# A change to a kernel

A Trainium2 kernel in raw Bass. Each change is traced through the code before it is run; then its result is given, and at the end why.

## The inputs

From the reference program:

~~~python
D_MODEL = 1024
BATCH = 1
SEQ = 1024
DEPTH = 2
A_HEADS = 8
A_HEAD_DIM = 64
A_WIDTH = A_HEADS * A_HEAD_DIM
DILATED_PATTERNS = ((128, 1), (512, 4), (2048, 16))
A_HALF_STEPS = 64
A_BLOCK = 64
REL_BUCKETS = 32
REL_MAX_DISTANCE = 1024
B_HEADS = 4
B_KEY_DIM = 128
B_VAL_DIM = 256
B_K_WIDTH = B_HEADS * B_KEY_DIM
B_V_WIDTH = B_HEADS * B_VAL_DIM
B_GATE_RANK = 16
B_GATE_NORMALIZER = 16.0
C_HEADS = 12
C_HEAD_DIM = 128
C_WIDTH = C_HEADS * C_HEAD_DIM
MIX_WIDTH = A_WIDTH + B_V_WIDTH
AB_IN_WIDTH = 3 * A_WIDTH + 2 * B_K_WIDTH + B_V_WIDTH + 2 * B_GATE_RANK + MIX_WIDTH
C_IN_WIDTH = 5 * C_WIDTH
CHUNK = 32
N_EVEN = (DEPTH + 1) // 2
N_ODD = DEPTH // 2
NORM_EPS = 1e-5
DEEPNORM_ALPHA = (2 * DEPTH) ** 0.25
DEEPNORM_BETA = (8 * DEPTH) ** -0.25
DEPTH_2 = 1
GRID_W = 64
CTX_LEN = 256
CHUNK_2 = 64
CONV_W = 5
POOL_WINDOWS = (2, 4, 8, 16)
POOL_DIM = D_MODEL // 4
POOL_GROUP = POOL_DIM // len(POOL_WINDOWS)
SSD_DIM = 3 * D_MODEL // 8
SSD_HEAD_DIM = 64
EPS = 1e-6
def setup_inputs(seed=0):
    out = dict(first_inputs(seed))
    for name, value in second_inputs(seed + 1).items():
        if name != "x":
            out[name + "_2"] = value
    return out
def setup_inputs(seed=0):
    import zlib
    import numpy as np
    out = dict(_drawn_inputs(seed))
    spreads = {}
    factors = {'gla_gate_up': 2.981,
     'gla_gate_bias': 6.769,
     'gla_norm': 8.0,
     'hgrn_lower_bounds': 8.0,
     'hgrn_norm': 8.0,
     'rel_bias': 8.0,
     'ctx_2': 5.227,
     'c_ctx_2': 7.363,
     'norm1_g_2': 3.071,
     'norm2_g_2': 5.32,
     'pool_scale_2': 6.87,
     'ssd_conv_b_2': 8.0,
     'ssd_d_2': 200.0,
     'ssd_norm_g_2': 5.53,
     'gdn_norm_g_2': 8.0}
    for name, (base, spread) in spreads.items():
        noise = np.random.default_rng([zlib.crc32(name.encode()), seed]).standard_normal(out[name].shape)
        drawn = base * np.exp(spread * noise) if base else spread * noise
        out[name] = __import__('jax').numpy.asarray(drawn.astype(out[name].dtype))
    for name, factor in factors.items():
        out[name] = (out[name] * factor).astype(out[name].dtype)
    return out
~~~

## The kernel

This version passes the check below. Parts that the changes do not touch are left out, as marked.

~~~python
from contextlib import ExitStack
import numpy as np
import concourse.bass as bass
from concourse import mybir
F32 = mybir.dt.float32
I32 = mybir.dt.int32
U32 = mybir.dt.uint32
ALU = mybir.AluOpType
ACT = mybir.ActivationFunctionType
AX_X = mybir.AxisListType.X
P = 128
D = 1024
KB = D // P
SEQ = 1024
BANK = 512
def wait(eng, sem, value):
    if not isinstance(value, int) or value > 0:
        eng.wait_ge(sem, value)
# ... lines 19 to 37 left out
        sb = lambda n, s, d=F32: ctx.enter_context(nc.sbuf_tensor(f"{tag}_{n}", s, d))
        sem = own_semaphores(nc, ctx, tag)
# ... lines 40 to 74 left out
CHANNEL, TOKEN = "channel", "token"
class Job:
    def __init__(self, kind, acts, tokens, weights, col, width, units, dst):
        self.kind, self.acts, self.tokens, self.weights = kind, acts, tokens, weights
        self.col, self.width, self.units, self.dst = col, width, units, dst
        if kind == CHANNEL:
            self.rows = min(width, P)
            self.blocks = width // self.rows
            self.span = min(tokens, BANK)
            self.fills = self.blocks * (tokens // self.span)
            self.staged = self.blocks * tokens
        else:
            self.rows = min(tokens, P)
            tiles = tokens // self.rows
            self.per = min(BANK // width, tiles)
            self.fills = tiles // self.per
            self.staged = tiles * width
def walk(eng, jobs, unit):
    u, f, before = 0, 0, 0
# ... lines 94 to 108 left out
def project(nc, tag, jobs):
    W = max(j.width for j in jobs)
    with ExitStack() as ctx:
        sb = lambda n, s, d=F32: ctx.enter_context(nc.sbuf_tensor(f"{tag}_{n}", s, d))
        sem = own_semaphores(nc, ctx, tag)
# ... lines 114 to 121 left out
        def _(sp):
            def load(job, i, u, f, before, column):
                if u >= 2:
                    sp.wait_ge(filled, 2 * job.fills * i + before)
                src = job.weights.rearrange("(k p) n -> p k n", p=P)[:, :, bass.ds(job.col + column, job.width)]
                sp.dma_start(wbuf[u % 2][:, :, 0:job.width], src).then_inc(w_loaded[u % 2], 16)
# ... lines 128 to 168 left out
        def _(act):
            moves = move(act, 0, lambda o, x: act.activation(o, x, ACT.Copy), act_moved)
            def move_and_store(job, i, u, f, before, column):
# ... lines 172 to 175 left out
                if job.kind == CHANNEL:
                    out = job.dst[bass.ds(column, job.width), :].rearrange("(b p) t -> p b t", p=job.rows)
                    src = stage[u % 2][0:job.rows, 0:job.blocks * job.tokens].rearrange("p (b t) -> p b t", b=job.blocks)
                else:
                    out = job.dst[:, bass.ds(column, job.width)].rearrange("(n p) c -> p n c", p=job.rows)
                    src = stage[u % 2][0:job.rows, 0:job.tokens // job.rows * job.width].rearrange("p (n c) -> p n c", c=job.width)
                act.dma_start(out, src).then_inc(stored[u % 2], 16)
# ... lines 183 to 188 left out
class Background:
    def __init__(self, sb, sem, pbank, jobs, slots, ring, banks, stages, lead=0):
        W = max(j.width for j in jobs)
        self.ring, self.banks, self.stages, self.slots, self.lead = ring, banks, stages, lead + slots, lead
# ... lines 193 to 202 left out
        total = sum(self.count(f) * self.columns(f) for f in range(lead, len(self.fills)))
# ... lines 204 to 233 left out
    def store(self, sp, f):
        u, n = self.fills[f]
        job, c = self.units[u]
        src = self.stage[f % self.stages]
        sp.wait_ge(self.moved, f + 1)
        if job.kind == CHANNEL:
            b, s = n % job.blocks, n // job.blocks * job.span
            at = c * job.width + b * job.rows
            sp.dma_start(job.dst[at:at + job.rows, s:s + job.span], src[0:job.rows, 0:job.span]).then_inc(self.stored[f % self.stages], 16)
        else:
            first, tall = n * job.per * job.rows, job.per * job.rows
            out = job.dst[first:first + tall, c * job.width:(c + 1) * job.width].rearrange("(q p) c -> p q c", p=job.rows)
            sp.dma_start(out, src[0:job.rows, 0:job.per * job.width].rearrange("p (q c) -> p q c", c=job.width)).then_inc(self.stored[f % self.stages], 16)
# ... lines 247 to 282 left out
    def move(self, act, g):
        for f, end in enumerate(self.ended_in):
# ... lines 285 to 289 left out
            act.activation(self.stage[f % self.stages][0:job.rows, 0:m], self.ps[f % self.banks][0:job.rows, 0:m], ACT.Copy).then_inc(self.moved, 1)
# ... lines 291 to 303 left out
def projected_scan(nc, tag, heads, xT, w, bounds, out, gate_out, q_scale):
    PC = P // CH
    POINTS = PC + 1
    PAIRS = POINTS * PC
# ... lines 308 to 341 left out
    for j in range(heads):
        mine = [f for f, (b, _) in enumerate(fills) if blocks[b][5] == j]
# ... lines 344 to 348 left out
    LEAD = 6
    with ExitStack() as ctx:
        sb = lambda n, s, d=F32: ctx.enter_context(nc.sbuf_tensor(f"{tag}_{n}", s, d))
        sem = own_semaphores(nc, ctx, tag)
        pbank = lambda n: ctx.enter_context(nc.psum_tensor(f"{tag}_{n}", [P, BANK], F32))
# ... lines 354 to 386 left out
        ps_a = [pbank("ps_a0"), pbank("ps_a1")]
# ... lines 388 to 405 left out
        def _(sp):
            def load(b):
# ... lines 408 to 410 left out
                src = w.rearrange("(k p) n -> p k n", p=P)[:, :, col:col + width]
                sp.dma_start(ring[:, b % RING, :, 0:width], src).then_inc(w_loaded[b % RING], 16)
# ... lines 413 to 690 left out
        def _(act):
            def move(f):
# ... lines 693 to 703 left out
                elif kind == "v":
                    wait(act, out_done, 2 * TILES * (n - 1))
                    act.activation(v_in[:, n % 2, 2 * part:2 * part + 2, :], bank[:, :].rearrange("p (q c) -> p q c", q=2), ACT.Copy).then_inc(moved, 1)
                else:
                    s = 4 * n + part
                    wait(act, gate_stored[s % GATES], 16 * (s // GATES))
                    act.activation(gstage[:, s % GATES, :, :], bank[:, :].rearrange("p (q c) -> p q c", q=2), ACT.Copy).then_inc(moved, 1)
# ... lines 711 to 724 left out
            def move_keys(h, p):
                act.wait_ge(turned, carried(h, p) + 1)
                wait(act, upd_done, carried(h, max(0, p - 1)))
                act.activation(k_tok[:, p % 2, :, :], ps_a[(TILES * h + p) % 2][:, 0:2 * P].rearrange("p (d c) -> p d c", d=2), ACT.Copy).then_inc(ktok_done, 1)
            def move_out(g):
                act.wait_ge(out_done, g + 1)
                wait(act, stored[g % 2], 32 * (g // 2))
                act.activation(o_stage[:, g % 2, :, :], ps_a[g % 2][:, 2 * P:4 * P].rearrange("p (d c) -> p d c", d=2), ACT.Copy).then_inc(out_moved, 1)
# ... lines 733 to 766 left out
def close_layer(nc, tag, x, x_next, xT_next, o, gate, gain, w_out, ln_gain, ln_bias, V, alpha, attn=None, attn_heads=0):
    WO = o[0].shape[1]
    H = WO // V
    A = attn_heads * 64
# ... lines 771 to 776 left out
    with ExitStack() as ctx:
        sb = lambda n, s, d=F32: ctx.enter_context(nc.sbuf_tensor(f"{tag}_{n}", s, d))
        sem = own_semaphores(nc, ctx, tag)
        pbank = lambda n: ctx.enter_context(nc.psum_tensor(f"{tag}_{n}", [P, BANK], F32))
# ... lines 781 to 809 left out
        summed, squared, gated = sem("summed"), sem("squared"), sem("gated")
# ... lines 811 to 832 left out
        def _(sp):
            def load(i, b):
# ... lines 835 to 838 left out
                if attn is not None:
                    sp.dma_start(parts[:, :, :], attn[:, rows(i, b), :].rearrange("a p n -> p a n")).then_inc(loaded[b], 16)
# ... lines 841 to 844 left out
            for dst, src in ((gains, gain), (lng, ln_gain), (lnb, ln_bias)):
                sp.dma_start(dst[:, :], row_to_all(src, dst.shape[1])).then_inc(vec_loaded, 16)
# ... lines 847 to 860 left out
        def _(pool):
# ... lines 862 to 865 left out
            def front(i, b):
                n = 2 * i + b
                pool.wait_ge(loaded[b], 16 * LOADS * i + 16 * LOADS)
                pool.tensor_tensor(of[:, b, :], of[:, b, :], ob[:, :], ALU.add).then_inc(summed, 1)
# ... lines 870 to 884 left out
        def _(act):
            act.wait_ge(consts, 1)
            def front(i, b):
                n = 2 * i + b
                act.wait_ge(loaded[b], 16 * LOADS * i + 16 * LOADS)
                if attn is not None:
# ... lines 891 to 893 left out
                act.wait_ge(summed, n + 1)
# ... lines 895 to 900 left out
            def move_y(i, b):
                n = 2 * i + b
                for g in range(NB // 4):
                    act.wait_ge(y_turned, 3 * n + g + 1)
                    wait(act, z_made, n)
                    act.activation(yT[:, 4 * g:4 * g + 4, :], ps_y[g][:, :].rearrange("p (j c) -> p j c", j=4), ACT.Copy).then_inc(y_moved, 1)
            def move_x(i, b):
                for h in range(2):
                    act.wait_ge(x_turned, 4 * i + 2 * b + h + 1)
                    act.activation(xT_next[:, 4 * h:4 * h + 4, rows(i, b)],
                                   ps_x[h][:, :].rearrange("p (j c) -> p j c", j=4), ACT.Copy).then_inc(x_moved, 1)
# ... lines 912 to 960 left out
        def _(dve):
            dve.wait_ge(consts, 1)
            def front(i, b):
# ... lines 964 to 967 left out
                if attn is not None:
# ... lines 969 to 1033 left out
AH, AE = 8, 64
# ... lines 1035 to 1037 left out
VEC = 384
VPAD = 256
# ... lines 1040 to 1045 left out
def bucket_constant():
# ... lines 1047 to 1049 left out
    for n, dil in enumerate(DILATIONS):
# ... lines 1051 to 1063 left out
def bias_vectors(nc, tag, rel_bias, buckets, vectors, vpad):
    with ExitStack() as ctx:
        sb = lambda n, s, d=F32: ctx.enter_context(nc.sbuf_tensor(f"{tag}_{n}", s, d))
        sem = own_semaphores(nc, ctx, tag)
# ... lines 1068 to 1074 left out
        def _(sp):
# ... lines 1076 to 1078 left out
            for first in (0, VPAD, VPAD + SEQ, VPAD + SEQ + P):
                if first != VPAD:
                    sp.dma_start(vpad[first:first + P, :], zero[:, :]).then_inc(stored, 16)
            sp.dma_start(vpad[P:2 * P, :], zero[:, :]).then_inc(stored, 16)
            sp.wait_ge(moved, 3)
            sp.dma_start(vectors, vec[:, :]).then_inc(stored, 16)
# ... lines 1085 to 1088 left out
            dve.memset(rb[REL_BUCKETS:REL_BUCKETS + 1, :], 1.0).then_inc(zeroed, 1)
            for n in range(3):
                dve.wait_ge(made, n + 1)
                dve.tensor_scalar(vec[:, n * VEC:(n + 1) * VEC], ps[n][0:AH, 0:VEC], 8.0, None, ALU.mult).then_inc(moved, 1)
        @block.tensor
        def _(pe):
            pe.wait_ge(loaded, 32)
# ... lines 1096 to 1106 stand in the diff
        pbank = lambda n: ctx.enter_context(nc.psum_tensor(f"{tag}_{n}", [P, BANK], F32))
        q = sb("q", [P, 2, SEQ])
        k = sb("k", [P, 2, KP])
        v = sb("v", [P, 2, 9 + 12 + 8, P])
        tab = sb("tab", [P, 2, 2, TAB_W])
        ident = sb("ident", [P, P])
# ... lines 1113 to 1116 left out
        stage = sb("stage", [P, ST, PAIR])
        ps_s = [pbank(f"ps_s{h}") for h in range(2)]
        ps_t, ps_o = pbank("ps_t"), pbank("ps_o")
        LOADS = 2 + 6 + 12
        STORES = (1, 4, 1)
        loaded = [sem("loaded0"), sem("loaded1")]
# ... lines 1123 to 1130 stand in the diff
            return 3 + t % 2 if d == 1 else 5
        def wide(d):
            return P if d == 2 else 2 * P
        def queries(tile, d, t, rows):
            if d == 0:
                return tile[rows, t * P:(t + 1) * P]
# ... lines 1137 to 1150 left out
        def _(sp):
            def load(j):
                b = j % 2
                rows = slice(P * j, P * (j + 1))
                sp.dma_start(q[:, b, :], qT[rows, :]).then_inc(loaded[b], 16)
                sp.dma_start(k[:, b, VPAD:VPAD + SEQ], kT[rows, :]).then_inc(loaded[b], 16)
                sp.dma_start(v[:, b, 0:9, :], vpad[VPAD - STEP:VPAD - STEP + 9 * P, rows].rearrange("(j p) c -> p j c", p=P)).then_inc(loaded[b], 16)
                for r in range(4):
                    sp.dma_start(v[:, b, 9 + 3 * r:12 + 3 * r, :],
                                 vpad[:, rows].rearrange("(j p r) c -> r p j c", p=P, r=4)[r]).then_inc(loaded[b], 16)
                sp.dma_start(v[:, b, 21:29, :], vpad[VPAD:VPAD + SEQ, rows].rearrange("(p t) c -> p t c", t=TILES)).then_inc(loaded[b], 16)
                for h in range(2):
                    head = vectors[2 * j + h:2 * j + h + 1, :]
                    for n, (d, c0, c1) in enumerate(TABLES):
                        at = TAB_AT[n] + TAB_WIDTH[n]
                        src = bass.AP(head.tensor, head.offset + d * VEC + VEC - P + 1 - c1, [[1, P], [1, c1 - c0]])
                        sp.dma_start(tab[:, b, h, at - c1:at - c0], src).then_inc(loaded[b], 16)
            def store(j, d):
                cols = slice(PAIR * j, PAIR * (j + 1))
                sp.wait_ge(o_moved, ST * j + TILES * (d + 1))
                mine = stage[:, TILES * d:TILES * (d + 1), :]
                if d == 0:
                    sp.dma_start(attn[d, :, cols].rearrange("(t p) c -> p t c", p=P), mine).then_inc(stored[d], 16)
                elif d == 1:
                    for r in range(4):
                        sp.dma_start(attn[d, :, cols].rearrange("(h p r) c -> r p h c", p=P, r=4)[r],
# ... lines 1177 to 1182 stand in the diff
                    store(j, s // TILES)
                if s == ST - 1 and j + 2 < HEADS:
                    sp.wait_ge(o_made, ST * (j + 1))
                    load(j + 2)
            bg.begin(sp)
# ... lines 1188 to 1202 stand in the diff
        def _(pool):
            make_identity(pool, ident)
            for b in range(2):
# ... lines 1206 to 1211 stand in the diff
        def _(pe):
            def score(g):
                j, s = g // ST, g % ST
                b, d, t = j % 2, s // TILES, s % TILES
                if s == 0:
                    pe.wait_ge(loaded[b], 16 * LOADS * (j // 2 + 1))
# ... lines 1218 to 1223 left out
            def turn(g):
                s = g % ST
# ... lines 1226 to 1232 left out
            def values(g):
                j, s = g // ST, g % ST
                b, d, t = j % 2, s // TILES, s % TILES
                pe.wait_ge(p_moved, g + 1)
                wait(pe, o_moved, g)
                n = wide(d) // P
                for h in range(2):
                    for c in range(n):
# ... lines 1241 to 1246 stand in the diff
            score(0)
            score(1)
            for g in range(HEADS * ST):
                turn(g)
                if g + 2 < HEADS * ST:
# ... lines 1252 to 1257 stand in the diff
        def _(dve):
            def bias(g):
                j, s = g // ST, g % ST
                b, d, t = j % 2, s // TILES, s % TILES
                if s % TILES == 0:
                    wait(dve, stored[d], 16 * STORES[d] * j)
                dve.wait_ge(scored, g + 1)
                wait(dve, p_done, g - 1)
                at = TAB_AT[table_of(d, t)]
                for h in range(2):
                    dve.tensor_tensor_reduce(s_sb[:, s % 2, h, 0:wide(d)], ps_s[h][:, 0:wide(d)],
                                             tab[:, b, h, at:at + wide(d)][:, ::-1], 1.0, -3e38, ALU.add, ALU.max,
# ... lines 1270 to 1275 stand in the diff
            dve.wait_ge(consts, 1)
            for g in range(HEADS * ST):
                if g % ST == 0:
                    dve.wait_ge(loaded[g // ST % 2], 16 * LOADS * (g // ST // 2 + 1))
# ... lines 1280 to 1285 stand in the diff
        def _(act):
            def exps(g):
                s = g % ST
                d = s // TILES
                act.wait_ge(biased, g + 1)
                wait(act, p_turned, g - 1)
                for h in range(2):
                    last = act.activation(p_sb[:, s % 2, h, 0:wide(d)], s_sb[:, s % 2, h, 0:wide(d)], ACT.Exp,
                                          bias=shift[:, s % 2, h:h + 1], scale=0.125, accum_out=stage[:, s, P + 2 + h:P + 3 + h])
                last.then_inc(p_done, 1)
            def move(g):
                s = g % ST
                n = wide(s // TILES) // P
# ... lines 1299 to 1307 stand in the diff
                bg.move(act, LEAD + g)
            move(HEADS * ST - 1)
            bg.move(act, LEAD + HEADS * ST)
EPS2 = 1e-6
CTX = 256
ROWS2 = SEQ + CTX
GRID_W = 64
GRID_H = SEQ // GRID_W
RANK = 16
def low_rank_scan(nc, tag, heads, V, qT, kT, vals, lowT, up, gate_bias, out, g_scale, q_scale, jobs):
    PC = P // CH
    POINTS = PC + 1
    PAIRS = POINTS * PC
# ... lines 1321 to 1323 left out
    LEAD = 4
    C = heads * P
    with ExitStack() as ctx:
        sb = lambda n, s, d=F32: ctx.enter_context(nc.sbuf_tensor(f"{tag}_{n}", s, d))
        sem = own_semaphores(nc, ctx, tag)
        pbank = lambda n: ctx.enter_context(nc.psum_tensor(f"{tag}_{n}", [P, BANK], F32))
# ... lines 1330 to 1352 left out
        bg = Background(sb, sem, pbank, jobs, 3 * STEPS, 3, 3, 3, lead=LEAD)
# ... lines 1354 to 1359 left out
        def _(sp):
            def load_keys(h):
                rows = slice(P * h, P * (h + 1))
                wait(sp, q_done, 2 * h)
                sp.dma_start(q_in[:, :], qT[rows, :]).then_inc(q_loaded, 16)
                wait(sp, k_done, 2 * h)
                sp.dma_start(k_in[:, :], kT[rows, :]).then_inc(k_loaded, 16)
# ... lines 1367 to 1613 left out
        def _(act):
# ... lines 1615 to 1635 left out
            def move_keys(h, p):
                act.wait_ge(turned, carried(h, p) + 1)
                wait(act, upd_done, carried(h, max(0, p - 1)))
                act.activation(k_tok[:, p % 2, :, :], ps_k[:, 0:2 * P].rearrange("p (d c) -> p d c", d=2), ACT.Copy).then_inc(ktok_done, 1)
            def move_out(g):
                act.wait_ge(out_done, g + 1)
                wait(act, stored[g % 2], 32 * (g // 2))
                act.activation(o_stage[:, g % 2, :, :], ps_o[:, 0:2 * V].rearrange("p (d c) -> p d c", d=2), ACT.Copy).then_inc(out_moved, 1)
# ... lines 1644 to 1683 left out
def modulate(nc, tag, x, tokens, gain, ada, ada_bias, row, shift_at, scale_at, hT, hT_cols=None, h=None):
    T = tokens // P
    DEPTH = 4
    with ExitStack() as ctx:
        sb = lambda n, s, d=F32: ctx.enter_context(nc.sbuf_tensor(f"{tag}_{n}", s, d))
        sem = own_semaphores(nc, ctx, tag)
# ... lines 1690 to 1704 left out
        def _(sp):
# ... lines 1706 to 1711 left out
            for n, src in enumerate((gain, ada[row, scale_at:scale_at + D], ada_bias[scale_at:scale_at + D],
                                     ada[row, shift_at:shift_at + D], ada_bias[shift_at:shift_at + D])):
                sp.dma_start(vecs[:, n, :], row_to_all(src, D)).then_inc(vec_loaded, 16)
# ... lines 1715 to 1760 left out
        def _(act):
# ... lines 1762 to 1770 left out
            for t in range(T):
                if t + 1 < T:
                    norm(t + 1)
                for g in range(2):
                    act.wait_ge(turned, 2 * t + g + 1)
                    act.activation(hT[:, 4 * g:4 * g + 4, t * P:(t + 1) * P],
                                   ps[(2 * t + g) % 4][:, :].rearrange("p (j c) -> p j c", j=4), ACT.Copy).then_inc(moved, 1)
# ... lines 1778 to 1790 left out
EDGE = 8
def pool_branch(nc, tag, uT, pool_w, pool_scale, yT):
    G = 64
    WIDE = SEQ + 2 * EDGE
    with ExitStack() as ctx:
        sb = lambda n, s, d=F32: ctx.enter_context(nc.sbuf_tensor(f"{tag}_{n}", s, d))
        sem = own_semaphores(nc, ctx, tag)
        u = sb("u", [P, 2, WIDE])
        sums = [sb(f"s{n}", [P, 2, WIDE]) for n in POOL_WINDOWS]
        ones = sb("ones", [P, 4 * EDGE])
# ... lines 1801 to 1891 left out
CONV_W = CTX_AT + CTX + HALO
def conv_silu(nc, tag, uT, w, bias, tok, chan=None, chan_from=0, jobs=None):
    C = uT.shape[0]
    NT = C // P
    LEAD = 2 if jobs else 0
    with ExitStack() as ctx:
        sb = lambda n, s, d=F32: ctx.enter_context(nc.sbuf_tensor(f"{tag}_{n}", s, d))
        sem = own_semaphores(nc, ctx, tag)
        u = sb("u", [P, 2, CONV_W])
        taps, shift = sb("taps", [P, TAPS, NT]), sb("shift", [P, NT])
        acc, out, stage = sb("acc", [P, 2, CONV_W]), sb("out", [P, 2, CONV_W]), sb("stage", [P, 2, T2, P])
        ident = sb("ident", [P, P])
        pbank = lambda n: ctx.enter_context(nc.psum_tensor(f"{tag}_{n}", [P, BANK], F32))
# ... lines 1905 to 1910 left out
        bg = Background(sb, sem, pbank, jobs, NT, 3, 3, 3, lead=LEAD) if jobs else None
# ... lines 1912 to 1970 left out
        def _(act):
# ... lines 1972 to 1982 left out
            for n in range(NT):
# ... lines 1984 to 1988 left out
                for g, (a, b) in enumerate(GROUPS):
                    act.wait_ge(turned, 3 * n + g + 1)
                    act.activation(stage[:, n % 2, a:b, :], ps[(3 * n + g) % 4][:, 0:(b - a) * P].rearrange("p (t c) -> p t c", c=P),
                                   ACT.Copy).then_inc(moved, 1)
# ... lines 1993 to 2024 left out
def token_decays(nc, tag, dt_raw, dt_bias, a_log, ab, gdn_bias, gdn_a_log, dt, beta, cum, from_start, to_end, whole, logs):
    N = 4 * SH
    with ExitStack() as ctx:
        sb = lambda n, s, d=F32: ctx.enter_context(nc.sbuf_tensor(f"{tag}_{n}", s, d))
        sem = own_semaphores(nc, ctx, tag)
# ... lines 2030 to 2033 left out
        tri, ones = sb("tri", [P, 2, P]), sb("ones", [P, P])
# ... lines 2035 to 2039 left out
        def _(sp):
# ... lines 2041 to 2045 left out
            for dst, src in ((shift[:, 0:2 * SH], dt_bias), (shift[:, 2 * SH:N], gdn_bias), (rate[:, 0:2 * SH], a_log), (rate[:, 2 * SH:N], gdn_a_log)):
                sp.dma_start(dst, row_to_all(flat(src), 2 * SH)).then_inc(loaded, 16)
        @block.gpsimd
        def _(pool):
            decay_masks(pool, tri)
            pool.memset(ones[:, :], 1.0).then_inc(consts, 1)
# ... lines 2052 to 2102 left out
def ssd_scan(nc, tag, tok, chan, z, d_skip, norm_g, dt, cum, from_start, to_end, whole, logs, y_out):
    BC = 2 * N_STATE
    HG = SH // 2 * SE
    with ExitStack() as ctx:
        sb = lambda n, s, d=F32: ctx.enter_context(nc.sbuf_tensor(f"{tag}_{n}", s, d))
        sem = own_semaphores(nc, ctx, tag)
        pbank = lambda n: ctx.enter_context(nc.psum_tensor(f"{tag}_{n}", [P, BANK], F32))
# ... lines 2110 to 2291 left out
PAIRS = GH // 2
# ... lines 2293 to 2296 left out
SUB = 32
QUARTERS = P // SUB
ROWS_B = HALF * GH
def unit_of(t, d):
    return next(2 * s + d for s in range(STEPS) if order(s, d) == t)
def gdn_prepare(nc, tag, tok, beta, cum, logs, k_n, qT, kT, H, beta_rows, diag, attn_out, jobs):
    LEAD = 3
    with ExitStack() as ctx:
        sb = lambda n, s, d=F32: ctx.enter_context(nc.sbuf_tensor(f"{tag}_{n}", s, d))
        sem = own_semaphores(nc, ctx, tag)
        pbank = lambda n: ctx.enter_context(nc.psum_tensor(f"{tag}_{n}", [P, BANK], F32))
# ... lines 2308 to 2324 left out
        bg = Background(sb, sem, pbank, jobs, 3 * T2, 3, 2, 3, lead=LEAD)
# ... lines 2326 to 2474 left out
        def _(act):
            act.wait_ge(beta_turned, 1)
            act.activation(beta_T[0:2 * T2 * GH, :], ps_t[0][0:2 * T2 * GH, 0:P], ACT.Copy).then_inc(beta_moved, 1)
# ... lines 2478 to 2482 left out
            for k, t in enumerate(TILE_ORDER):
                bg.move(act, LEAD + 3 * k)
                for m, dst in enumerate((qT, kT)):
                    act.wait_ge(turned, 2 * k + m + 1)
                    act.activation(dst[:, :, t * P:(t + 1) * P], ps_t[m][:, 0:PAIRS * P].rearrange("p (g i) -> p g i", g=PAIRS),
                                   ACT.Copy).then_inc(t_moved, 1)
# ... lines 2489 to 2491 left out
                for m in range(2):
                    out = kk[:, k % 2, :, :].rearrange("p (g m) i -> p m g i", m=2)[:, m]
                    act.activation(out, ps_t[m][:, 0:PAIRS * P].rearrange("p (g i) -> p g i", g=PAIRS), ACT.Copy).then_inc(kk_moved, 1)
# ... lines 2495 to 2498 left out
def gdn_base(nc, tag, beta_rows, diag, lower_rows, upper_rows, jobs):
    PARTS = sum(j.units * j.fills for j in jobs)
    with ExitStack() as ctx:
        sb = lambda n, s, d=F32: ctx.enter_context(nc.sbuf_tensor(f"{tag}_{n}", s, d))
        sem = own_semaphores(nc, ctx, tag)
        pbank = lambda n: ctx.enter_context(nc.psum_tensor(f"{tag}_{n}", [P, BANK], F32))
# ... lines 2505 to 2511 left out
        bg = Background(sb, sem, pbank, jobs, 1, 3, 4, 3, lead=PARTS)
# ... lines 2513 to 2516 left out
        def _(sp):
            sp.wait_ge(cleared, 1)
            for b in range(2):
                for q in range(QUARTERS):
                    src = beta_rows[2 * ROWS_B * b:2 * ROWS_B * (b + 1), SUB * q:SUB * (q + 1)].rearrange("(x d) i -> x d i", d=2)
                    sp.dma_start(rows[valid(q), b, :, :], src).then_inc(rows_loaded, 16)
# ... lines 2523 to 2577 left out
        def _(act):
            for g in range(bg.slots + 1):
                bg.move(act, g)
            for b in range(2):
# ... lines 2582 to 2584 left out
                act.activation(S_T[:, :, :, :], S[:, b, :, :, :].rearrange("p d j i -> p d i j"), ACT.Copy).then_inc(base_turned, 1)
def gdn_levels(nc, tag, beta, H, lower_rows, upper_rows, inv_out):
    with ExitStack() as ctx:
        sb = lambda n, s, d=F32: ctx.enter_context(nc.sbuf_tensor(f"{tag}_{n}", s, d))
        sem = own_semaphores(nc, ctx, tag)
        pbank = lambda n: ctx.enter_context(nc.psum_tensor(f"{tag}_{n}", [P, BANK], F32))
# ... lines 2591 to 2596 left out
        ps_a, ps_e = [pbank("ps_a0"), pbank("ps_a1")], [pbank("ps_e0"), pbank("ps_e1")]
# ... lines 2598 to 2727 left out
        def _(act):
# ... lines 2729 to 2738 left out
            for k in range(T2):
                for g in range(2):
# ... lines 2741 to 2744 left out
                    act.activation(F_T[:, k % 2, three(g), :], bank(ps_f[g]), ACT.Copy).then_inc(f_moved, 1)
# ... lines 2746 to 2748 left out
        def _(dve):
            dve.wait_ge(consts, 1)
            def moving(k):
                t = TILE_ORDER[k]
                for g in range(2):
                    dve.wait_ge(x32_made, 2 * k + 1 + g)
                    wait(dve, p_made, k - 1)
                    for q in range(QUARTERS):
                        part, at = quarter(q), SUB * (1 - q % 2)
                        src = bank(ps_a[g])[part, :, quarter(q ^ 1)]
# ... lines 2759 to 2791 left out
def gdn_scan(nc, tag, inv, attn, tok, k_n, qT, kT, beta, from_start, to_end, whole, gate_ab, norm_g, y_out):
    with ExitStack() as ctx:
        sb = lambda n, s, d=F32: ctx.enter_context(nc.sbuf_tensor(f"{tag}_{n}", s, d))
        sem = own_semaphores(nc, ctx, tag)
        pbank = lambda n: ctx.enter_context(nc.psum_tensor(f"{tag}_{n}", [P, BANK], F32))
# ... lines 2797 to 2824 left out
        def _(sp):
# ... lines 2826 to 2828 left out
            for s in range(STEPS):
                for d in DIRS:
                    wait(sp, new_made[d], s - 1)
                    sp.dma_start(inv_t[d][:, s % 2, :], inv[2 * s + d]).then_inc(inv_loaded[d][s % 2], 16)
                    if s >= FIRST:
                        wait(sp, o_made[d], s - 1 - FIRST)
                        sp.dma_start(att_t[d][:, s % 2, :], attn[2 * s + d]).then_inc(att_loaded[d][s % 2], 16)
# ... lines 2836 to 3002 left out
        def _(act):
# ... lines 3004 to 3011 left out
            for s in range(STEPS):
                for d in DIRS:
# ... lines 3014 to 3016 left out
                    act.activation(new[d][:, :], ps_n[d][:, 0:GW], ACT.Copy).then_inc(new_moved[d], 1)
# ... lines 3018 to 3024 left out
def mix_and_route(nc, tag, x, x_next, h, pool_yT, y_ssd, y_gdn, w_out, ada, ada_bias, norm_g, router_w, idx, gates, start_weights):
# ... lines 3026 to 3029 left out
    with ExitStack() as ctx:
        sb = lambda n, s, d=F32: ctx.enter_context(nc.sbuf_tensor(f"{tag}_{n}", s, d))
        sem = own_semaphores(nc, ctx, tag)
        pbank = lambda n: ctx.enter_context(nc.psum_tensor(f"{tag}_{n}", [P, BANK], F32))
# ... lines 3034 to 3046 left out
        top, total = sb("top", [P, TILES]), sb("total", [P, TILES])
# ... lines 3048 to 3060 left out
        def _(sp):
            def load(t):
                rows = slice(t * P, (t + 1) * P)
                wait(sp, summed, t - 1)
                wait(sp, turned, 2 * (t - 1))
                for src, dst in ((y_ssd, y[:, t % 2, 0, :]), (y_gdn, y[:, t % 2, 1, :]), (x, xt[:, t % 2, :])):
                    sp.dma_start(dst, src[rows, :]).then_inc(loaded[t % 2], 16)
# ... lines 3068 to 3070 left out
            for dst, src in ((gate[:, :], ada[0, GATE:GATE + D]), (out[:, 0, :], ada_bias[GATE:GATE + D]),
                             (scaled[:, :], ada[0, SCALE:SCALE + D]), (part[:, 0, :], ada_bias[SCALE:SCALE + D]), (gain[:, :], norm_g),
                             (shift[:, :], ada[0, SHIFT:SHIFT + D]), (part[:, 1, :], ada_bias[SHIFT:SHIFT + D])):
                sp.dma_start(dst, row_to_all(src, D)).then_inc(vecs_loaded, 16)
            sp.dma_start(rw[:, :, :], router_w.rearrange("(k p) e -> p k e", p=P)).then_inc(rw_loaded, 16)
            def store(t):
                rows = slice(t * P, (t + 1) * P)
                sp.wait_ge(summed, t + 1)
# ... lines 3079 to 3092 left out
        def _(pool):
# ... lines 3094 to 3102 left out
            for t in range(TILES):
                pool.wait_ge(gated, t + 1)
                pool.tensor_tensor(part[:, t % 2, :], part[:, t % 2, :], xt[:, t % 2, :], ALU.add).then_inc(summed, 1)
# ... lines 3106 to 3159 left out
        def _(act):
            act.wait_ge(consts, 1)
            def move_y(t):
                for g in range(2):
                    act.wait_ge(turned, 2 * t + g + 1)
                    wait(act, made, t - 1)
                    act.activation(yT[:, t % 2, 3 * g:3 * g + 3, :], ps_t[g][:, 0:3 * P].rearrange("p (j c) -> p j c", j=3),
                                   ACT.Copy).then_inc(t_moved, 1)
            def norm(t):
                b = t % 2
                act.wait_ge(summed, t + 1)
# ... lines 3171 to 3173 left out
            def move_h(t):
                for g in range(2):
                    act.wait_ge(h_turned, 2 * t + g + 1)
                    wait(act, l_made, t - 1)
                    act.activation(hT[:, t % 2, 4 * g:4 * g + 4, :], ps_h[g][:, :].rearrange("p (j c) -> p j c", j=4), ACT.Copy).then_inc(h_moved, 1)
# ... lines 3179 to 3189 left out
        def _(dve):
# ... lines 3191 to 3225 left out
            dve.reciprocal(top[:, :], total[:, :])
# ... lines 3227 to 3249 left out
def expert_buffers(nc, ctx, tag):
    sb = lambda n, s: ctx.enter_context(nc.sbuf_tensor(f"{tag}_{n}", s, F32))
    sem = own_semaphores(nc, ctx, tag)
    wg, wu, wd = sb("wg", [P, 2, KB, FF]), sb("wu", [P, 2, KB, FF]), sb("wd", [P, 2, FF // P, D])
    return (wg, wu, wd, [sem("gu_loaded0"), sem("gu_loaded1")], [sem("d_loaded0"), sem("d_loaded1")])
def experts_and_norm(nc, tag, h, idx, gates, weights, w_gate, w_up, w_down, total, ada, ada_bias, gate_at, gain, out):
    FB = FF // P
    with ExitStack() as ctx:
        sb = lambda n, s, d=F32: ctx.enter_context(nc.sbuf_tensor(f"{tag}_{n}", s, d))
        sem = own_semaphores(nc, ctx, tag)
        pbank = lambda n: ctx.enter_context(nc.psum_tensor(f"{tag}_{n}", [P, BANK], F32))
# ... lines 3261 to 3270 left out
        xT = sb("xT", [P, 2, KB, P])
# ... lines 3272 to 3287 left out
        def _(sp):
            for n, src in enumerate((ada[0, gate_at:gate_at + D], ada_bias[gate_at:gate_at + D], gain)):
                sp.dma_start(vecs[:, n, :], row_to_all(src, D)).then_inc(vecs_loaded, 16)
# ... lines 3291 to 3295 left out
            for t in range(TILES):
                sp.dma_start(tt[:, t, :], total[t * P:(t + 1) * P, :]).then_inc(t_loaded[t], 16)
# ... lines 3298 to 3303 left out
        def _(pool):
# ... lines 3305 to 3314 left out
            def scatter(n, b):
# ... lines 3316 to 3320 left out
                pool.indirect_dma_start(out=total, out_offset=bass.IndirectOffsetOnAxis(ap=idx_out[b][:, 0:1], axis=0),
# ... lines 3322 to 3376 left out
        def _(act):
            def move_x(n, b):
                for g in range(2):
                    act.wait_ge(turned, 2 * n + g + 1)
                    act.activation(xT[:, b, 4 * g:4 * g + 4, :], ps_t[g][:, :].rearrange("p (j c) -> p j c", j=4), ACT.Copy).then_inc(t_moved, 1)
            def one(i, b, more):
# ... lines 3383 to 3390 left out
                act.activation(hidT[:, :, :], ps_h[:, :].rearrange("p (j c) -> p j c", j=FB), ACT.Copy).then_inc(h_moved, 1)
# ... lines 3392 to 3404 left out
        def _(pe):
# ... lines 3406 to 3414 left out
            def one(i, b, more):
# ... lines 3416 to 3419 left out
                for k in range(KB):
                    last = pe.matmul(ps_g[:, :], xT[:, b, k, :], wg[:, b, k, :], start=(k == 0), stop=(k == KB - 1))
                last.then_inc(g_made, 1)
                pe.wait_ge(hid_done, n)
                for k in range(KB):
                    last = pe.matmul(ps_u[:, :], xT[:, b, k, :], wu[:, b, k, :], start=(k == 0), stop=(k == KB - 1))
# ... lines 3426 to 3451 left out
def network(nc, x, w_in_ab, gla_gate_up, gla_gate_bias, gla_norm, w_out_ab, w_in_c, hgrn_bounds, hgrn_norm, w_out_c,
            rel_bias, ln_gain, ln_bias, c_2, ctx_2, c_ctx_2, norm1_g_2, norm2_g_2, ada_w_2, ada_b_2, w_in_2, w_out_2,
# ... lines 3454 to 3456 left out
    dram = lambda name, *shape: nc.dram_tensor(name, list(shape), F32).ap()
    A, B, C = 512, 1024, 1536
    x1, x2, x3, h = (dram(n, SEQ, D) for n in ("x1", "x2", "x3", "h"))
    ada = dram("ada", 2, 6 * D)
    alpha = 2 ** 0.5
    scale = P ** -0.5
    with nc.sbuf_tensor("xT", [P, KB, SEQ], F32) as xT:
        transpose_in(nc, "tin", x[0], xT, SEQ)
        vpad, vectors, attn = dram("vpad", SEQ + 2 * VPAD, A), dram("vectors", AH, 3 * VEC), dram("attn", 3, SEQ, A + 16)
        qa, ka, qb, kb = (dram(n, A, SEQ) for n in ("qa", "ka", "qb", "kb"))
        vb, low, gate_l0 = dram("vb", SEQ, B), dram("low", 2 * RANK, SEQ), dram("gate_l0", SEQ, A + B)
        gla_o = [dram(f"gla_o{d}", SEQ, B) for d in range(2)]
        bias_vectors(nc, "bv", rel_bias, buckets, vectors, vpad)
        with nc.sbuf_tensor("sT", [P, KB, 2], F32) as sT:
            condition(nc, "cond", c_2, c_ctx_2, sT)
            w = w_in_ab[0]
            project(nc, "in0", [
                Job(CHANNEL, xT, SEQ, w, 0, 256, 2, qa),
                Job(CHANNEL, xT, SEQ, w, A, 256, 2, ka),
                Job(TOKEN, xT, SEQ, w, 2 * A, 256, 2, vpad[VPAD:VPAD + SEQ, :]),
            ])
            dilated_attention(nc, "att", qa, ka, vpad, vectors, attn, [
                Job(CHANNEL, xT, SEQ, w, 5 * A + B, 2 * RANK, 1, low),
# ... lines 3480 to 3489 stand in the diff
        gate_l1 = dram("gate_l1", SEQ, C)
        hgrn_o = [dram(f"hgrn_o{d}", SEQ, C) for d in range(2)]
        projected_scan(nc, "hgrn", C // P, xT, w_in_c[0], hgrn_bounds, hgrn_o, gate_l1, scale)
        close_layer(nc, "end1", x1, x2, xT, hgrn_o, gate_l1, hgrn_norm[0], w_out_c[0], ln_gain[1], ln_bias[1], P, alpha)
    poolT, pooledT = dram("poolT", 2 * P, SEQ), dram("pooledT", 2 * P, SEQ)
    z, dt_raw = dram("z", SEQ, Z_WIDTH), dram("dt_raw", ROWS2, DT_WIDTH)
# ... lines 3496 to 3510 left out
    with ExitStack() as outer:
# ... lines 3512 to 3515 left out
        with ExitStack() as ctx:
            sb = lambda n, s: ctx.enter_context(nc.sbuf_tensor(n, s, F32))
            k_n = sb("gdn_k_n", [P, T2, GW])
            qT, kT = (sb(n, [P, PAIRS, ROWS2]) for n in ("gdn_qT", "gdn_kT"))
            with nc.sbuf_tensor("hT", [P, KB, SEQ], F32) as hT:
                with nc.sbuf_tensor("hT_cols", [P, KB, SEQ], F32) as hT_cols, nc.sbuf_tensor("hcT", [P, KB, CTX], F32) as hcT:
                    modulate(nc, "mod1", x2, SEQ, norm1_g_2[0], ada, ada_b_2[0], 0, 0, D, hT, hT_cols)
                    modulate(nc, "modc", ctx_2[0], CTX, norm1_g_2[0], ada, ada_b_2[0], 1, 0, D, hcT)
                    project(nc, "in2", [
                        Job(TOKEN, hT, SEQ, w, dt_at, DT_WIDTH, 1, dt_raw[lat, :]),
                        Job(CHANNEL, hT_cols, SEQ, w, qkv_at, 256, 4, qkvT[:, lat]),
                        Job(CHANNEL, hT_cols, SEQ, w, qkv_at + 1024, 128, 1, qkvT[1024:QKV_WIDTH, lat]),
                        Job(TOKEN, hT_cols, SEQ, w, gate_at + first, GATE_AB - first, 1, gate_ab[lat, first:GATE_AB]),
                        Job(TOKEN, hcT, CTX, w, dt_at, DT_WIDTH, 1, dt_raw[con, :]),
                        Job(CHANNEL, hcT, CTX, w, qkv_at, 256, 4, qkvT[:, con]),
                        Job(CHANNEL, hcT, CTX, w, qkv_at + 1024, 128, 1, qkvT[1024:QKV_WIDTH, con]),
                        Job(TOKEN, hcT, CTX, w, ab_at, 2 * DT_WIDTH, 1, gate_ab[con, Z_WIDTH:GATE_AB]),
                    ])
                    conv_silu(nc, "cgdn", qkvT, gdn_conv_w_2[0], None, qkv, jobs=[
                        Job(TOKEN, hT_cols, SEQ, w, gate_at, first, 1, gate_ab[lat, 0:first]),
                        Job(CHANNEL, hcT, CTX, w, xbc_at, 128, 7, xbcT[:, con]),
# ... lines 3537 to 3539 left out
                with nc.sbuf_tensor("gdn_H", [P, T2, GH, P], F32) as H:
                    gdn_prepare(nc, "gdnp", qkv, beta, cum, logs, k_n, qT, kT, H, beta_rows, diag, attn_out, [
                        Job(CHANNEL, hT, SEQ, w, xbc_at, 128, 7, xbcT[:, lat]),
                    ])
                    gdn_base(nc, "gdnb", beta_rows, diag, lower_rows, upper_rows, [
                        Job(CHANNEL, hT, SEQ, w, 0, 128, 2, poolT),
                        Job(TOKEN, hT, SEQ, w, 2 * P, 192, 2, z),
# ... lines 3547 to 3549 left out
            gdn_scan(nc, "gdns", inv_out, attn_out, qkv, k_n, qT, kT, beta, from_start, to_end, whole, gate_ab, gdn_norm_g_2[0], y_gdn)
        ssd_scan(nc, "ssd", xbc, bcT, z, ssd_d_2[0], ssd_norm_g_2[0], dt, *decays, y_ssd)
    pool_branch(nc, "pool", poolT, pool_w_2[0], pool_scale_2[0], pooledT)
    with ExitStack() as ctx:
# ... lines 3554 to 3557 left out
        mix_and_route(nc, "mix", x2, x3, h, pooledT, y_ssd, y_gdn, w_out_2[0], ada, ada_b_2[0], norm2_g_2[0], router_w_2[0],
                      idx, gates, lambda sp, e: load_expert(sp, weights, wg, wu, wd, e, e))
        experts_and_norm(nc, "exp", h, idx, gates, weights, wg, wu, wd, x3, ada, ada_b_2[0], 5 * D, final_norm_g_2, out[0])
_INS = ['x', 'w_in_ab', 'gla_gate_up', 'gla_gate_bias', 'gla_norm', 'w_out_ab', 'w_in_c', 'hgrn_lower_bounds',
        'hgrn_norm', 'w_out_c', 'rel_bias', 'ln_gain', 'ln_bias', 'c_2', 'ctx_2', 'c_ctx_2', 'norm1_g_2', 'norm2_g_2',
        'ada_w_2', 'ada_b_2', 'w_in_2', 'w_out_2', 'pool_w_2', 'pool_scale_2', 'ssd_conv_w_2', 'ssd_conv_b_2',
# ... lines 3564 to 3584 left out
~~~

## The check

Each version is built for the chip and then run in the instruction-level simulator with its race detector on. The run must end, and the outputs must be finite and agree with the reference within bounds. A version can fail by a data race, a semaphore race, a deadlock, NaN or inf, wrong values, a read of memory that it has not written, or a refusal by the build. The simulator fills memory that was never written with NaN and refuses most reads of bytes that still belong to an earlier tile.

## Change 1, to the kernel above

~~~diff
--- before.py
+++ after.py
@@ -1096,11 +1096,14 @@
             pe.wait_ge(zeroed, 2)
             for n in range(3):
                 pe.matmul(ps[n][0:AH, 0:VEC], rb[:, :], bk[:, n * VEC:(n + 1) * VEC], start=True, stop=True).then_inc(made, 1)
-def dilated_attention(nc, tag, qT, kT, vpad, vectors, attn, jobs):
+def dilated_attention(nc, tag, qT, kT, vpad, vectors, attn, jobs, sT, ada_w, ada):
     ST = 3 * TILES
     KP = VPAD + SEQ + VPAD
     HEADS = AH // 2
     LEAD = 6
+    ADA_W = 256
+    ADA_UNITS = 6 * D // ADA_W
+    BOTH_ROWS = 2 * D // ADA_W
     with ExitStack() as ctx:
         sb = lambda n, s, d=F32: ctx.enter_context(nc.sbuf_tensor(f"{tag}_{n}", s, d))
         sem = own_semaphores(nc, ctx, tag)
@@ -1123,8 +1126,22 @@
         names = ("consts", "scored", "biased", "p_done", "p_turned", "p_moved", "o_made", "o_moved")
         consts, scored, biased, p_done, p_turned, p_moved, o_made, o_moved = (sem(n) for n in names)
         stored = [sem(f"stored{n}") for n in range(3)]
-        bg = Background(sb, sem, pbank, jobs, HEADS * ST, 3, 4, 3, lead=LEAD)
+        w_ada = sb("w_ada", [P, 2, KB, ADA_W])
+        acc, ones, row = sb("acc", [P, 2, 2, ADA_W]), sb("ones", [P, 1]), sb("row", [1, 2, 2, ADA_W])
+        ps_a = pbank("ps_a")
+        ada_loaded, ada_stored = [sem("ada_loaded0"), sem("ada_loaded1")], [sem("ada_stored0"), sem("ada_stored1")]
+        weighted, summed, row_moved = (sem(n) for n in ("weighted", "summed", "row_moved"))
+        bg = Background(sb, sem, pbank, jobs, HEADS * ST, 3, 3, 3, lead=LEAD)
         block = ctx.enter_context(nc.Block())
+        def rows_of(u):
+            return 2 if u < BOTH_ROWS else 1
+        def due(u):
+            return unit_ends[u] // 3 + 2
+        PRODUCTS = [(u, kb, r) for u in range(ADA_UNITS) for kb in range(KB) for r in range(rows_of(u))]
+        unit_ends = [n for n, (u, kb, r) in enumerate(PRODUCTS) if kb == KB - 1 and r == rows_of(u) - 1]
+        def products_in(g):
+            return range(3 * g, min(3 * g + 3, len(PRODUCTS)))
+        unit_due = {due(u): u for u in range(ADA_UNITS)}
         def table_of(d, t):
             if d == 0:
                 return 1 if t == 0 else 2 if t == TILES - 1 else 0
@@ -1177,6 +1194,14 @@
                                      mine[:, 2 * r:2 * r + 2, :]).then_inc(stored[d], 16)
                 else:
                     sp.dma_start(attn[d, :, cols].rearrange("(p t) c -> p t c", t=TILES), mine).then_inc(stored[d], 16)
+            def load_ada(u):
+                wait(sp, weighted, u - 1)
+                src = ada_w[:, u * ADA_W:(u + 1) * ADA_W].rearrange("(k p) n -> p k n", p=P)
+                sp.dma_start(w_ada[:, u % 2, :, :], src).then_inc(ada_loaded[u % 2], 16)
+            def store_ada(u):
+                sp.wait_ge(row_moved, u + 1)
+                n = rows_of(u)
+                sp.dma_start(ada[0:n, u * ADA_W:(u + 1) * ADA_W].rearrange("(a r) c -> a r c", a=1), row[:, u % 2, 0:n, :]).then_inc(ada_stored[u % 2], 16)
             def late(g):
                 j, s = g // ST, g % ST
                 if s % TILES == TILES - 1:
@@ -1188,15 +1213,24 @@
             sp.wait_ge(consts, 1)
             load(0)
             load(1)
+            load_ada(0)
+            load_ada(1)
             for g in range(LEAD):
                 bg.transfer(sp, g)
             for g in range(HEADS * ST):
                 bg.transfer(sp, LEAD + g)
+                if g - 2 in unit_due:
+                    u = unit_due[g - 2]
+                    store_ada(u)
+                    if u + 2 < ADA_UNITS:
+                        load_ada(u + 2)
                 if g > 2:
                     late(g - 3)
             for g in range(HEADS * ST - 3, HEADS * ST):
                 late(g)
             bg.end(sp)
+            for b in range(2):
+                sp.wait_ge(ada_stored[b], 8 * ADA_UNITS)
             for d in range(3):
                 sp.wait_ge(stored[d], 16 * STORES[d] * HEADS)
         @block.gpsimd
@@ -1206,6 +1240,8 @@
                 pool.memset(k[:, b, 0:VPAD], 0.0)
                 pool.memset(k[:, b, VPAD + SEQ:KP], 0.0)
                 pool.memset(tab[:, b, :, :], 8 * NEG)
+            pool.drain()
+            pool.memset(ones[:, :], 1.0)
             pool.drain()
             pool.memset(ident[0:1, 0:1], 1.0).then_inc(consts, 1)
         @block.tensor
@@ -1241,6 +1277,11 @@
                         last = pe.matmul(ps_o[:, h * AE:(h + 1) * AE], pT[:, s % 2, h, c, :], v[:, b, v_block(d, t) + c, h * AE:(h + 1) * AE],
                                          start=(c == 0), stop=(c == n - 1))
                 last.then_inc(o_made, 1)
+            def total(u):
+                n = rows_of(u)
+                pe.wait_ge(weighted, u + 1)
+                wait(pe, row_moved, u)
+                pe.matmul(ps_a[0:1, 0:n * ADA_W], ones[:, :], acc[:, u % 2, 0:n, :], start=True, stop=True).then_inc(summed, 1)
             pe.wait_ge(consts, 1)
             for g in range(LEAD):
                 bg.multiply(pe, g)
@@ -1252,6 +1293,8 @@
                     score(g + 2)
                 if g:
                     values(g - 1)
+                if g in unit_due:
+                    total(unit_due[g])
                 bg.multiply(pe, LEAD + g)
             values(HEADS * ST - 1)
         @block.vector
@@ -1270,6 +1313,17 @@
                                              stage[:, s, P + h:P + h + 1])
                 dve.drain()
                 dve.tensor_scalar(shift[:, s % 2, :], stage[:, s, P:P + 2], -0.125, None, ALU.mult).then_inc(biased, 1)
+            def weigh(u, kb, r):
+                if kb == 0 and r == 0:
+                    dve.wait_ge(ada_loaded[u % 2], 16 * (u // 2 + 1))
+                    wait(dve, summed, u - 1)
+                mine, w, s = acc[:, u % 2, r, :], w_ada[:, u % 2, kb, :], sT[:, kb, r:r + 1]
+                if kb == 0:
+                    last = dve.tensor_scalar(mine, w, s, None, ALU.mult)
+                else:
+                    last = dve.scalar_tensor_tensor(out=mine, in0=w, scalar=s, in1=mine, op0=ALU.mult, op1=ALU.add)
+                if kb == KB - 1 and r == rows_of(u) - 1:
+                    last.then_inc(weighted, 1)
             def move_out(g):
                 dve.wait_ge(o_made, g + 1)
                 dve.tensor_copy(stage[:, g % ST, 0:P], ps_o[:, 0:P]).then_inc(o_moved, 1)
@@ -1280,6 +1334,10 @@
                 bias(g)
                 if g > 1:
                     move_out(g - 2)
+                for n in products_in(g):
+                    if n % 2 == 0:
+                        dve.drain()
+                    weigh(*PRODUCTS[n])
             move_out(HEADS * ST - 2)
             move_out(HEADS * ST - 1)
         @block.scalar
@@ -1299,9 +1357,16 @@
                 act.wait_ge(p_turned, g + 1)
                 wait(act, o_made, g - 1)
                 act.activation(pT[:, s % 2, :, 0:n, :], ps_t[:, :].rearrange("p (h c q) -> p h c q", h=2, q=P)[:, :, 0:n, :], ACT.Copy).then_inc(p_moved, 1)
+            def move_row(u):
+                n = rows_of(u)
+                act.wait_ge(summed, u + 1)
+                wait(act, ada_stored[u % 2], 16 * (u // 2))
+                act.activation(row[:, u % 2, 0:n, :], ps_a[0:1, 0:n * ADA_W].rearrange("p (r c) -> p r c", c=ADA_W), ACT.Copy).then_inc(row_moved, 1)
             for g in range(LEAD):
                 bg.move(act, g)
             for g in range(HEADS * ST):
+                if g - 1 in unit_due:
+                    move_row(unit_due[g - 1])
                 exps(g)
                 if g:
                     move(g - 1)
@@ -3480,10 +3545,9 @@
                 Job(CHANNEL, xT, SEQ, w, 3 * A, 256, 2, qb),
                 Job(CHANNEL, xT, SEQ, w, 4 * A, 256, 2, kb),
                 Job(TOKEN, xT, SEQ, w, 5 * A, 256, 4, vb),
-            ])
+            ], sT, ada_w_2[0], ada)
             low_rank_scan(nc, "gla", 4, B // 4, qb, kb, vb, low, gla_gate_up[0], gla_gate_bias[0], gla_o, 1 / 16, scale, [
                 Job(TOKEN, xT, SEQ, w, 5 * A + B + 2 * RANK, 256, 6, gate_l0),
-                Job(TOKEN, sT, 2, ada_w_2[0], 0, 256, 24, ada),
             ])
         close_layer(nc, "end0", x[0], x1, xT, gla_o, gate_l0, gla_norm[0], w_out_ab[0], ln_gain[0], ln_bias[0],
                     B // 4, alpha, attn=attn, attn_heads=AH)
~~~

### Trace

1. Hunks in order.
- Signature: gains `sT, ada_w, ada`; constants `ADA_W` = 256, `ADA_UNITS` = 6144/256 = 24, `BOTH_ROWS` = 2048/256 = 8.
- Buffers `w_ada`, `acc`, `ones`, `row`; PSUM `ps_a`; semaphores `ada_loaded`, `ada_stored`, `weighted`, `summed`, `row_moved`; Background banks 4 to 3; product schedule.
- SP: `load_ada`, `store_ada`, their calls, a final wait.
- Pool: a memset of `ones` and a drain.
- PE: `total(u)` at `g in unit_due`.
- DVE: `weigh`, three products per g, `drain` when `n % 2 == 0`.
- ACT: `move_row` at `g - 1 in unit_due`.
- Network: new arguments; the `ada` job leaves `low_rank_scan`.

2. Schedule numbers. Units 0 to 7 have 16 products each (n = 0..127), and units 8 to 23 have 8 each (128..255). HEADS*ST = 4*24 = 96 slots of three reach 288, so all 256 fit; the last is in slot 85. `due(23)` = 255//3 + 2 = 87, and SP handles it at g = 89, below 96. The due values differ, since the ends are at least 8 apart (135 gives 47, 143 gives 49, 151 gives 52). Every unit is totalled, moved and stored.

3. PSUM and SBUF. `ps_s` 2, `ps_t`, `ps_o`, `ps_a` and three Background banks make 8, the limit. `ps_a` takes n*256 fp32 in one bank, at most 512. The SBUF growth is 16 KiB for `w_ada`, 4 KiB for `acc`, 4 KiB for `row` and a few bytes; the whole total cannot be formed because the width `TAB_W` and some buffers are left out.

4. Does anybody read `ada` row 1 beyond the columns stored? Row 1 is stored for u < 8, columns 0..2047. The `modc` call reads row 1 at shift 0 and scale D, so columns 0..2047. `mix_and_route` reads `ada[0, ...]`. The `modulate` call for row 0 and the experts also have all of row 0. Nothing unwritten is read.

5. Who writes `ones`, `sT` and `w_ada`? Pool sets `ones`, drains, then increments `consts`; PE and DVE wait on `consts`. `sT` comes from the earlier `condition` call. `w_ada` is loaded per parity: `load_ada(u)` waits `weighted >= u - 1`, so unit u-2 is finished. The count for unit u is 16*(u//2 + 1), and the next DMA on that semaphore is issued only after `store_ada(u)`, which lies behind `weighted`. One DMA per semaphore is in flight, so the count is sound.

6. Rotation of `acc`, `ps_a` and `row`. DVE on unit u waits `summed >= u - 1`, which covers the total of unit u-2, the previous user of that half. PE waits `row_moved >= u` before reusing `ps_a`. ACT waits `ada_stored[u % 2] >= 16*(u//2)`, which covers the store of u-2. At the end each parity has 12 stores, 192 = 8*24. These close.

7. Can the new waits form a cycle? Take u = 10: its first product is n = 144, DVE slot 48. It needs `summed >= 9`, from `total(8)` at PE g = 47; that iteration's `score(49)` needs the scores of 48 consumed, and `bias(48)` precedes the products of slot 48. It also needs `load_ada(10)`, issued by SP at g = 49 after `move_row(8)`, which is at the head of ACT iteration 48 and needs only `total(8)`. Before it SP runs `bg.transfer(sp, LEAD + 49)`, while PE may be held inside iteration 48 at `score(50)`. Whether that transfer asks for a fill ended in slot LEAD+48 lies in left-out lines of Background. The printed lines show no cycle; the point stays open.

8. DVE accumulation. Every `scalar_tensor_tensor` has `in1=mine` and `out=mine`: it reads what the product of the previous kb wrote. The Trainium skill's Vector engine page says the flush between operations does not make a same-engine read-after-write safe; a semaphore wait, an intervening DVE operation or strict ordering is what removed the stale reads. The kernel itself places `dve.drain()` between `tensor_tensor_reduce` and the reader of its accumulator. So where is the drain between each pair?

9. Two-row units. Products run (kb 0, r 0), (kb 0, r 1), (kb 1, r 0), ... so n = 0 and 1 write different rows, n = 2 is preceded by a drain and reads row 0, and n = 3 reads row 1 written at n = 1, before that drain. The same pattern holds through n = 127. The even drain covers this part.

10. One-row units. From n = 128, consecutive n are consecutive kb on the same `acc[:, u % 2, 0, :]`. n = 128 is in slot 42 and n = 129 opens slot 43; `bias(43)` has a drain between them, so that pair is closed. Slot 43 holds 129, 130, 131: a drain stands before 130, and none before 131. Product 130 is (8, 2, 0), writing `acc[:, 0, 0, :]`. Product 131 is (8, 3, 0), reading and writing the same 256 columns as the very next DVE instruction.

11. Does anything in `weigh` order 130 and 131? Its waits, `ada_loaded` and `summed`, run only for kb == 0, and `weighted` is incremented only at the last product. Neither is met at kb = 3, and neither would wait for product 130 anyway. In slot 44, n = 132 and n = 134 have drains, while 133 directly follows 132, both on unit 8's row. The pattern repeats up to n = 255. The hazard does not depend on the schedule: the pairs are adjacent in every run.

12. Consequence for values. In-place element order might hide the fault numerically, since each column is read long after its own write began; the access is nevertheless unordered read-after-write and write-after-write on SBUF, the kind that the race detector examines.

13. Forecast: the strongest finding is the missing drain between products 130 and 131 and their like, reached at slot 43 on every schedule. The possible cycle through left-out Background lines ranks far below. The expected first failure is a data race on `acc`.

Verdict before the run: it fails with a data race (chance of passing: 8 in 100).

### Result

The version failed with a data race.

~~~text
RaceCondition: Single-core race (core 0)
READ(att_acc) without proper synchronization with prior op WRITE(att_acc) which is DVE instruction #426, but this READ is only synchronized with DVE instructions through #425.
Prior Instruction I-3435 : DVE TensorScalarPtr out=[dt.float32@att_acc_set:[[1024, 128], [1, 256]]] in=[dt.float32@att_w_ada_set+512:[[4096, 128], [1, 256]], dt.float32@sT_set+4:[[16, 128], [1, 1]], dt.float32@att_acc_set:[[1024, 128], [1, 256]]] op0=AluOpType.mult reverse0=False op1=AluOpType.add reverse1=False apply_transpose=False is_tensor_scalar_addr=False is_scalar_tensor_tensor=True is_tensor_tensor_scan=False negate_second_output=False 
Current Instruction I-3436 : DVE TensorScalarPtr out=[dt.float32@att_acc_set:[[1024, 128], [1, 256]]] in=[dt.float32@att_w_ada_set+768:[[4096, 128], [1, 256]], dt.float32@sT_set+6:[[16, 128], [1, 1]], dt.float32@att_acc_set:[[1024, 128], [1, 256]]] op0=AluOpType.mult reverse0=False op1=AluOpType.add reverse1=False apply_transpose=False is_tensor_scalar_addr=False is_scalar_tensor_tensor=True is_tensor_tensor_scan=False negate_second_output=False 
~~~

## Trying a fix

Step 10 found this fault. DVE #426 is I-3435, offsets `att_w_ada_set+512` and `sT_set+4`, kb 2: product 130. I-3436, at `+768` and `+6`, is product 131, and reads the `acc` row unfenced. A drain before every product with r == 0 fences every reuse.

~~~diff
--- before.py
+++ after.py
@@ -1336,5 +1336,5 @@
                     move_out(g - 2)
                 for n in products_in(g):
-                    if n % 2 == 0:
+                    if PRODUCTS[n][2] == 0:
                         dve.drain()
                     weigh(*PRODUCTS[n])
~~~

In units 0 to 7, r == 0 falls on the same even n, so their drains stay as they were. From n = 128 every product has r == 0 and is now fenced from its predecessor. No buffer or semaphore count changes. The remaining risk is a hidden fault after slot 43, chiefly a cycle in which SP iteration 49 waits in `bg.transfer` before `load_ada(10)`, on which DVE slot 48 depends. That is less likely than a pass. Chance of passing: 86 in 100.

The patched version passed the check.

The run confirms that the added drains remove the reported race and that no second failure follows in the simulator; the patched version was not run on a chip. The patch cures the fault and gives up back-to-back products in one-row units. It adds a drain at 64 odd n, 22 of which open a slot, where `bias(g)` already drains. The forecast's wait in `bg.transfer` was a guess at left-out lines.

## Why change 1 failed

The deciding rule comes from the race detector's message: a DVE read must be synchronized with the prior DVE write of the same bytes. Before the change no `weigh` accumulated in place here, and the accumulator outputs of `tensor_tensor_reduce` had their own `dve.drain()` before the reader. In units 0 to 7 the even-n drain gave the same protection.

On a chip the harm is unclear. The Trainium skill's Vector engine page says same-engine read-after-write is not made safe by the automatic flush, but its measured stale cases are a just-written statistic and a tile's tail, not a same-position pass over 256 fp32 columns.

The trace in hindsight. The forecast of the trace was right. Steps 10 and 11 decided it. Step 12's "might hide the fault numerically" is a guess that no run tests. Step 7 left a possible cycle open because it rested on left-out Background lines; the patched version keeps the same waits and ran to its end, so that cycle did not occur there. Step 7 is also wrong that `move_row(8)` needs only `total(8)`: it waits for `ada_stored[0]` to reach 64 as well, which the store of unit 6 completes, and SP issues that store earlier, at g = 41. The same run answers step 3's open SBUF total: the buffers fit. No second fault was established.

To carry over. When drains between in-place accumulations on DVE are placed by the parity of a flat product index, check every unit shape: where the rows per unit drop from two to one, adjacent products share a destination, and each such pair needs an ordering between its two products, which a drain that already stands there can give.
